# A change to a kernel

A Trainium2 kernel in Tile. Each change is traced through the code before it is run; then its result is given, and at the end why.

## The inputs

From the reference program:

~~~python
D_MODEL = 2048
BATCH = 1
SEQ = 256
DEPTH = 2
N_A_LAYERS = DEPTH // 2
N_B_LAYERS = DEPTH - N_A_LAYERS
SSM_GROUP = 16
SSM_GROUPS = D_MODEL // SSM_GROUP
SSM_STATE = 64
SCAN_CHUNK = 128
DT_MIN = 1e-3
DT_MAX = 1e-1
HEAD_DIM = 128
N_HEADS = D_MODEL // (2 * HEAD_DIM)
D_FF = 4 * D_MODEL
ROPE_THETA = 10000.0
Q_BLOCK = 128
EPS = 1e-6
LAMBDA_STD = 0.1
kernel_name = 's5_diffattn_yoco_hybrid'
_drawn_inputs = setup_inputs
def setup_inputs(seed: int = 0) -> dict:
    key = jax.random.key(seed)
    ks = jax.random.split(key, 32)
    f32 = jnp.float32
    D, G, N, P = D_MODEL, SSM_GROUPS, SSM_STATE, SSM_GROUP
    def nrm(k, shape, std):
        return jax.random.normal(k, shape, f32) * std
    def gain(k, shape):
        return 1.0 + 0.02 * jax.random.normal(k, shape, f32)
    n_idx = jnp.arange(N, dtype=f32)
    return {
        'x': jax.random.normal(ks[0], (BATCH, SEQ, D), f32),
        'mix_pre_g': gain(ks[1], (DEPTH, D)),
        'mix_post_g': gain(ks[2], (DEPTH, D)),
        'mlp_pre_g': gain(ks[3], (DEPTH, D)),
        'mlp_post_g': gain(ks[4], (DEPTH, D)),
        'ssm_w_in': nrm(ks[5], (N_A_LAYERS, D, D), D ** -0.5),
        'ssm_a_re': -0.5 + 0.01 * jax.random.normal(ks[6], (N_A_LAYERS, G, N), f32),
        'ssm_a_im': math.pi * n_idx + 0.01 * jax.random.normal(ks[7], (N_A_LAYERS, G, N), f32),
        'ssm_log_dt': jax.random.uniform(ks[8], (N_A_LAYERS, G), f32, math.log(DT_MIN), math.log(DT_MAX)),
        'ssm_b_re': nrm(ks[9], (N_A_LAYERS, G, N, P), (0.5 / P) ** 0.5),
        'ssm_b_im': nrm(ks[10], (N_A_LAYERS, G, N, P), (0.5 / P) ** 0.5),
        'ssm_c_re': nrm(ks[11], (N_A_LAYERS, G, P, N), (0.5 / N) ** 0.5),
        'ssm_c_im': nrm(ks[12], (N_A_LAYERS, G, P, N), (0.5 / N) ** 0.5),
        'ssm_d': nrm(ks[13], (N_A_LAYERS, D), 1.0),
        'ssm_w_glu': nrm(ks[14], (N_A_LAYERS, D, 2 * D), D ** -0.5),
        'kv_norm_g': gain(ks[15], (D,)),
        'w_kv': nrm(ks[16], (D, 2 * D), D ** -0.5),
        'attn_w_q': nrm(ks[17], (N_B_LAYERS, D, D), D ** -0.5),
        'lam_q1': nrm(ks[18], (N_B_LAYERS, HEAD_DIM), LAMBDA_STD),
        'lam_k1': nrm(ks[19], (N_B_LAYERS, HEAD_DIM), LAMBDA_STD),
        'lam_q2': nrm(ks[20], (N_B_LAYERS, HEAD_DIM), LAMBDA_STD),
        'lam_k2': nrm(ks[21], (N_B_LAYERS, HEAD_DIM), LAMBDA_STD),
        'attn_subln_g': gain(ks[22], (N_B_LAYERS, 2 * HEAD_DIM)),
        'attn_w_o': nrm(ks[23], (N_B_LAYERS, D, D), D ** -0.5),
        'mlp_w_up': nrm(ks[24], (DEPTH, D, D_FF), D ** -0.5),
        'mlp_w_down': nrm(ks[25], (DEPTH, D_FF, D), D_FF ** -0.5),
    }
def setup_inputs(seed=0):
    import zlib
    import numpy as np
    out = dict(_drawn_inputs(seed))
    spreads = {}
    factors = {'mix_pre_g': 3.195,
     'mix_post_g': 2.824,
     'mlp_pre_g': 3.263,
     'mlp_post_g': 3.559,
     'ssm_a_re': 8.0,
     'kv_norm_g': 4.644,
     'lam_k1': 8.0,
     'lam_q2': 8.0,
     'attn_subln_g': 6.137}
    for name, (base, spread) in spreads.items():
        noise = np.random.default_rng([zlib.crc32(name.encode()), seed]).standard_normal(out[name].shape)
        drawn = base * np.exp(spread * noise) if base else spread * noise
        out[name] = __import__('jax').numpy.asarray(drawn.astype(out[name].dtype))
    for name, factor in factors.items():
        out[name] = (out[name] * factor).astype(out[name].dtype)
    return out
~~~

## The kernel

This version passes the check below. Parts that the changes do not touch are left out, as marked.

~~~python
import math
from contextlib import ExitStack
import numpy as np
import concourse.bass as bass
import concourse.tile as tile
from concourse import mybir
from concourse.masks import make_identity
F32 = mybir.dt.float32
F32R = mybir.dt.float32r
I32 = mybir.dt.int32
AF = mybir.ActivationFunctionType
ALU = mybir.AluOpType
AX = mybir.AxisListType
PSUM = bass.MemoryType.PSUM
DRAM = bass.MemoryType.DRAM
MUL, ADD, SUB, MAX, MIN = ALU.mult, ALU.add, ALU.subtract, ALU.max, ALU.min
NP = 10
GLU = "6 7 8 9 0 1 15 2 14 3 13 4 12 5 11 10"
FINE = 512
NFINE = 6
GRP = 4
NADD = 5
GRPK = 4
ORDER = "P0 W W W W P1 W W W W D0 P2 D1 P3 W W W W D2 P4 D3 P5 W W W W D4 P6 D5 P7 D6 D7"
P = 128
D = 2048
L = 256
NT = D // P
G = 128
NS = 64
SG = 16
NH = 8
HD = 128
EPS = 1e-6
ROUND = 12582912.0
LAMBDA_INIT = 0.8 - 0.6 * math.exp(-0.3)
(G_MIXPRE0, G_MIXPOST0, G_MLPPRE0, G_MLPPOST0, G_MIXPRE1, G_MIXPOST1, G_MLPPRE1, G_MLPPOST1, G_KV) = range(9)
def trunk(tc, io, stop=None):
    nc = tc.nc
    V, S, T, GP = nc.vector, nc.scalar, nc.tensor, nc.gpsimd
    DMA = nc.sync
    cnt = [0]
    def nm(s):
        cnt[0] += 1
        return f"{s}_{cnt[0]}"
    def bc(ap, axis, n):
        a = ap.unsqueeze(axis)
        sh = list(a.shape)
        sh[axis] = n
        return a.broadcast_to(sh)
    def dview(ap, offset, dims):
        return bass.AP(ap.tensor, ap.offset + offset, dims)
    ctx = ExitStack()
    def pool(name, **kw):
        return ctx.enter_context(tc.tile_pool(name=name, **kw))
# ... lines 56 to 58 left out
    banks = {"m": pm_st.enter_context(tc.tile_pool(name="pm", bufs=4, space=PSUM))}
    def gbank():
        return pg.tile([P, 512], F32, name=nm("gb"), tag="g")
    def mbank():
        return banks["m"].tile([P, 512], F32, name=nm("mb"), tag="m")
    xa = cons.tile([P, NT // 2, 2 * L], F32R, name="xa")
    ident = cons.tile([P, P], F32, name="ident")
    ones = cons.tile([P, P], F32, name="ones")
    consts = cons.tile([P, 9 * NT + 8], F32, name="gains")
    gains, eps, rtok = consts[:, 0 : 9 * NT + 2], consts[:, 9 * NT + 2 : 9 * NT + 3], consts[:, 9 * NT + 4 : 9 * NT + 6]
    h = cons.tile([P, NT, L], F32, name="h")
    y = cons.tile([P, NT, L], F32, name="y")
    make_identity(nc, ident)
    V.memset(ones, 1.0)
    V.memset(eps, EPS)
    def gain(which, dt):
        return gains[:, which * NT + dt : which * NT + dt + 1]
    class Slots:
        def __init__(self):
            self.pools, self.n = {}, 0
        def set(self, name, p, k, first=False):
            if k and first:
                self.pools = {name: (p, k), **self.pools}
            elif k:
                self.pools[name] = (p, k)
            else:
                self.pools.pop(name, None)
            self.n = 0
        def next(self):
            order = [p for p, k in self.pools.values() for _ in range(k)]
            self.n += 1
            return order[(self.n - 1) % len(order)]
    def edge(p, n):
        p.tile([P, n // 4], F32, name=nm("edge"), bufs=1)
    raws, splits = Slots(), Slots()
    raws.set("main", pool("wr", bufs=2), 2)
    fine = [0]
    pinned = []
    mark = [None, None]
    def pin(skip, n):
        pinned[:] = [()] * skip + [[i.ins for i in mark]] * n
    def chunk(dram, split=True):
        raw = raws.next().tile([P, 2048], F32, name=nm("raw"), tag="raw")
        DMA.dma_start(raw, dram)
        if not split:
            return raw
        p = splits.next()
        hi = p.tile([P, 2048], F32R, name=nm("whi"), tag="whi")
        lo = p.tile([P, 2048], F32R, name=nm("wlo"), tag="wlo")
        n = 2048
        if fine[0] > 0:
            fine[0] -= 1
            n = FINE
        with ExitStack() as es:
            pin = pinned.pop(0) if pinned else ()
            for i in pin:
                es.enter_context(tc.issue_after(i))
            for c in range(0, 2048, n):
                S.copy(hi[:, c : c + n], raw[:, c : c + n])
                V.tensor_tensor(lo[:, c : c + n], raw[:, c : c + n], hi[:, c : c + n].bitcast(F32), op=SUB)
        return hi, lo
    late = {}
    def tmp(tag, n=L, bufs=None, pool_=None):
        return (pool_ or late["small"]).tile([P, n], F32, name=nm(tag), tag=tag, bufs=bufs)
    class Moving:
        def __init__(self, a, b):
            self.p = (a, b)
        def both(self, kt):
            return self.p[kt // 8][:, kt % 8, :]
        def hi(self, kt):
            return self.p[kt // 8][:, kt % 8, 0:L]
        def lo(self, kt):
            return self.p[kt // 8][:, kt % 8, L : 2 * L]
    def split_to(dst, dt, src):
        mark[0] = S.copy(dst.hi(dt), src)
        mark[1] = V.tensor_tensor(dst.lo(dt), src, dst.hi(dt).bitcast(F32), op=SUB)
    def gemm_b(jobs, x, kts, group=1, tail=1):
        i = 0
        while i < len(jobs):
            n = group if i == 0 else 1
            cur = jobs[i : i + n]
            one = [i + j >= len(jobs) - tail for j in range(len(cur))]
            i += n
            ws = [j[0]() for j in cur]
            pss = [gbank() for _ in cur]
            nk = len(kts)
            for ki, kt in enumerate(kts):
                for (hi, lo, off), ps, o in zip(ws, pss, one):
                    c = slice(off + ki * P, off + ki * P + P)
                    f, l = ki == 0, ki == nk - 1
                    if o:
                        T.matmul(ps[:, 0:L], hi[:, c], x.hi(kt), start=f, stop=False)
                        T.matmul(ps[:, 0:L], hi[:, c], x.lo(kt), start=False, stop=False)
                        T.matmul(ps[:, 0:L], lo[:, c], x.hi(kt), start=False, stop=l)
                    else:
                        T.matmul(ps, hi[:, c], x.both(kt), start=f, stop=False)
                        T.matmul(ps[:, L : 2 * L], lo[:, c], x.hi(kt), start=False, stop=l)
            for j, ps, o in zip(cur, pss, one):
                j[1]((ps, None if o else cross(ps)))
    def added(acc, out, other=None):
        ps, cr = acc
        if cr is None and other is None:
            S.copy(out, ps[:, 0:L])
        elif cr is None:
            V.tensor_tensor(out, ps[:, 0:L], other, op=ADD)
        elif other is None:
            V.tensor_tensor(out, ps[:, 0:L], cr, op=ADD)
        else:
            V.tensor_tensor(out, other, cr, op=ADD)
            V.tensor_tensor(out, out, ps[:, 0:L], op=ADD)
    def gemm_f32(jobs, x, nk):
        for get, ev in jobs:
            w, off = get()
            ps = gbank()
            for kt in range(nk):
                T.matmul(ps[:, 0:L], w[:, off + kt * P : off + kt * P + P], x[:, kt, :], start=(kt == 0), stop=(kt == nk - 1))
            ev((ps, None))
    def cross(ps):
        cr = tmp("cr", bufs=2)
        S.copy(cr, ps[:, L : 2 * L])
        return cr
    class SumSq:
        def __init__(self, which):
            self.g, self.n = which, 0
        def add(self, i, src):
            if self.n > 1:
                mark[1] = V.tensor_tensor(self.acc, self.acc, self.last, op=ADD)
            t = tmp("sq3" if self.n else "acc_sq", n=3 * L, bufs=1)[:, 0:L]
            mark[0] = S.activation(t, src, AF.Square)
            S.activation(src, src, AF.Copy, scale=gain(self.g, i))
            if self.n:
                self.last = t
            else:
                self.acc = t
            self.n += 1
        def mean_eps(self, n):
            ps = mbank()
            T.matmul(ps[:, 0:L], ones, self.acc, start=True, stop=False)
            T.matmul(ps[:, 0:L], ones, self.last, start=False, stop=True)
            return ps[:, 0:L], 1.0 / n
    class Sums3:
        def __init__(self, which):
            self.g, self.n = which, 0
        def add(self, i, src):
            if self.n > 1:
                mark[1] = V.tensor_tensor(self.acc, self.acc, self.last, op=ADD)
            t = tmp("sq3" if self.n else "acc_sq", n=3 * L, bufs=1)
            mark[0] = S.activation(t[:, 0:L], src, AF.Square)
            S.activation(src, src, AF.Copy, scale=gain(self.g, i))
            S.activation(t[:, L : 2 * L], src, AF.Square)
            V.tensor_tensor(t[:, 2 * L : 3 * L], src, h[:, i, :], op=MUL)
            if self.n:
                self.last = t
            else:
                self.acc = t
            self.n += 1
        def mean_eps(self, n):
            ps = mbank()
            T.matmul(ps[:, 0:L], ones, self.acc[:, 0:L], start=True, stop=False)
            T.matmul(ps[:, 0:L], ones, self.last[:, 0:L], start=False, stop=True)
            self.ps = mbank()
            T.matmul(self.ps, ones, self.acc[:, L : 3 * L], start=True, stop=False)
            T.matmul(self.ps, ones, self.last[:, L : 3 * L], start=False, stop=True)
            return ps[:, 0:L], 1.0 / n
        def of_h(self, r):
            t = tmp("t", bufs=2)
            V.tensor_tensor(t, self.ps[:, 0:L], r, op=MUL)
            V.scalar_tensor_tensor(t, self.ps[:, L : 2 * L], 2.0, t, op0=MUL, op1=ADD)
            V.tensor_tensor(t, t, r, op=MUL)
            V.tensor_tensor(late["hss"], late["hss"], t, op=ADD)
            V.tensor_scalar(late["hss"], late["hss"], 0.0, None, op0=MAX)
    class Known:
        def mean_eps(self, n):
            return late["hss"], 1.0 / n
    def rstd_of(sums):
        ps, scale = sums
        sd = tmp("rst", bufs=2, pool_=late["p"])
        S.activation(sd, ps, AF.Sqrt, bias=eps, scale=scale)
        r = tmp("rst", bufs=2, pool_=late["p"])
        V.reciprocal(r, sd)
        return r
    def rvar_of(sums):
        ps, scale = sums
        ms = tmp("rst", bufs=2, pool_=late["p"])
        V.tensor_scalar(ms, ps, scale, EPS, op0=MUL, op1=ADD)
        r = tmp("rst", bufs=2, pool_=late["p"])
        V.reciprocal(r, ms)
        return r
    def finish(r):
        banks = []
        for i in range(NADD):
            ps = mbank() if i < 2 else gbank()
            T.matmul(ps, ident, h[:, 2 * i : 2 * i + 2, :].rearrange("p j t -> p (j t)"), start=True, stop=False)
            banks.append(ps)
        for i in range(NT // 2):
            hv = h[:, 2 * i : 2 * i + 2, :]
            yv = y[:, 2 * i : 2 * i + 2, :]
            V.tensor_tensor(yv, yv, bc(r, 1, 2), op=MUL)
            if i < NADD:
                T.matmul(banks[i], ident, yv.rearrange("p j t -> p (j t)"), start=False, stop=True)
                S.copy(hv, banks[i].rearrange("p (j t) -> p j t", t=L))
            else:
                (V if i == NT // 2 - 1 else GP).tensor_tensor(hv, hv, yv, op=ADD)
            DMA.dma_start(io["out"][2 * i * P : 2 * i * P + 2 * P, :].rearrange("(j p) t -> p j t", p=P), hv)
    def post_norm(ss, outs):
        fine[0] = NFINE
        sums = ss.mean_eps(D)
        if outs is None:
            rp = late["hss"]
            sd = tmp("rst", bufs=2, pool_=late["p"])
            S.activation(sd, sums[0], AF.Sqrt, bias=eps, scale=sums[1])
            V.reciprocal(rp, sd)
            return finish(rp)
        r = rstd_of(sums)
        dt = 0
        for n in (1, 1) + (2,) * (NT // 2 - 1):
            hv, yv = h[:, dt : dt + n, :], y[:, dt : dt + n, :]
            V.tensor_tensor(yv, yv, bc(r, 1, n), op=MUL)
            V.tensor_tensor(hv, hv, yv, op=ADD)
            for i in range(dt, dt + n):
                for dst, gpre in outs[:1]:
                    pre(dst, i, gpre)
            dt += n
        ss.of_h(r)
        return Known()
    def pre(dst, dt, gpre):
        S.activation(dst.hi(dt), h[:, dt, :], AF.Copy, scale=gain(gpre, dt))
        V.scalar_tensor_tensor(dst.lo(dt), h[:, dt, :], gain(gpre, dt), dst.hi(dt).bitcast(F32), op0=MUL, op1=SUB)
    def s5():
        right = ExitStack()
        def rp(name, **kw):
            return right.enter_context(tc.tile_pool(name=name, side="right", **kw))
        zp = rp("z32", bufs=1)
        z32 = zp.tile([P, 8, L], F32, name="z32")
        rstd_tok = zp.tile([P, 2], F32, name="rstd_tok")
        sum_tok = zp.tile([P, 2], F32, name="sum_tok")
        tbs = ExitStack()
        tb = tbs.enter_context(tc.tile_pool(name="tb", bufs=1, side="right", reuse_waits="tile"))
        dr = rp("dr", bufs=1, space=DRAM)
        rot_scr = dr.tile([P, 2, 64, 32], F32, name="rot_scr")
        T1 = tb.tile([P, 9, G], F32, name="T1")
        T2 = tb.tile([P, 9, G], F32, name="T2")
        rho_n = tb.tile([P, 64], F32, name="rho_n")
        AR = tb.tile([P, 8, G], F32, name="AR")
        AI = tb.tile([P, 8, G], F32, name="AI")
        dd = tb.tile([P, 32, 2, SG], F32, name="dd")
        sg = ExitStack()
        ps_ = sg.enter_context(tc.tile_pool(name="sg", bufs=1, side="right", reuse_waits="tile"))
        def st(n=NS, tag=None):
            return ps_.tile([P, n], F32, name=nm("st"), tag=tag or nm("stt"))
        are, aim, ldt = st(), st(), st(1)
# ... lines 310 to 315 left out
        for q in range(4):
            parts = 4 if q == 0 else 1
            if q < 2:
                w = raws.next().tile([P, 2048], F32, name=nm("raw"), tag="raw")
# ... lines 320 to 329 left out
        def tt(o, a, b, op):
            V.tensor_tensor(o, a, b, op=op)
            return o
# ... lines 333 to 345 left out
        step = exp_acc(ldt, 1)
# ... lines 347 to 349 left out
        V.tensor_scalar(ex, lre, step, None, op0=MUL)
        V.tensor_scalar(th, aim, step, None, op0=MUL)
# ... lines 352 to 354 left out
        V.tensor_scalar(kf, t, ROUND, None, op0=SUB)
# ... lines 356 to 360 left out
        V.tensor_scalar(r, r, 0.5, None, op0=MUL)
# ... lines 362 to 366 left out
        V.scalar_tensor_tensor(sn, sn, 1.0, r, op0=ADD, op1=MUL)
# ... lines 368 to 370 left out
        V.tensor_scalar(cs, cs, 1.0, None, op0=ADD)
# ... lines 372 to 374 left out
        V.scalar_tensor_tensor(ui, sn, 2.0, cs, op0=MUL, op1=MUL)
        pw = ps_.tile([P, 9, 2, NS], F32, name="pw")
# ... lines 377 to 380 left out
        sa = ps_.tile([P, 9, NS], F32, name="sa")
        sb = ps_.tile([P, 9, NS], F32, name="sb")
        def cmul(o_re, o_im, ar, ai, br, bi, n):
            a, b = sa[:, 0:n, :], sb[:, 0:n, :]
            tt(a, ar, br, MUL)
            tt(b, ai, bi, MUL)
            tt(o_re, a, b, SUB)
            tt(a, ar, bi, MUL)
            tt(b, ai, br, MUL)
            tt(o_im, a, b, ADD)
        for src, n in ((1, 1), (2, 2), (4, 4)):
# ... lines 392 to 396 left out
        nai = ps_.tile([P, 8, NS], F32, name="nai")
        V.tensor_scalar(nai, pw[:, 0:8, 1, :], -1.0, None, op0=MUL)
        par = ps_.tile([P, 8, 2, 2, NS], F32, name="par")
# ... lines 400 to 402 left out
        for dst, o in ((AR, 0), (AI, 1)):
# ... lines 404 to 423 left out
        Bt = ps_.tile([P, 9, 3, NS], F32, name="Bt")
# ... lines 425 to 432 left out
        for dst, o in ((T1, 0), (T2, 1)):
# ... lines 434 to 439 left out
        for k in range(3):
# ... lines 441 to 450 left out
            else:
                u8 = ps_.tile([P, 3, 2, NS], F32, name="u8")
# ... lines 453 to 456 left out
        ps = mbank()
        for i in range(3):
            T.transpose(ps[:, i * P : i * P + P], u8[:, i].rearrange("p r n -> p (r n)"), ident)
        up = ps_.tile([P, 5, 2, 64], F32, name="up")
# ... lines 461 to 465 left out
        rot = ps_.tile([P, 2, 64, 32], F32, name="rot")
        ra = ps_.tile([P, 64, 16], F32, name="ra")
        rb = ps_.tile([P, 64, 16], F32, name="rb")
# ... lines 469 to 489 left out
        pat = ps_.tile([P, 2, SG], F32, name="pat")
        dskip = ps_.tile([P, 32, SG], F32, name="dskip")
# ... lines 492 to 496 left out
        V.tensor_tensor(dd, bc(dskip, 2, 2), bc(pat, 1, 32), op=MUL)
        sg.close()
        uns = ExitStack()
        un = uns.enter_context(tc.tile_pool(name="un", bufs=2, side="right", reuse_waits="tile"))
        rho_t = [un.tile([P, 2, 8, 32], F32, name=nm("rho"), tag=f"rho{i}", bufs=1) for i in range(2)]
        STt = [un.tile([P, 2, 2, 4, 32], F32, name=nm("STt"), tag=f"ST{i}", bufs=1) for i in range(2)]
# ... lines 503 to 505 left out
        Mt = [un.tile([P, 16, 8, SG], F32, name=nm("M"), tag=f"M{i}", bufs=1) for i in range(2)]
        E01 = [un.tile([P, 16, 3, SG], F32, name=nm("E01"), tag=f"E01{i}", bufs=1) for i in range(2)]
# ... lines 508 to 510 left out
        def ut(tag, shape, bufs=None):
            return un.tile([P] + list(shape), F32, name=nm(tag), tag=tag, bufs=bufs)
        us = {}
        z2 = Moving(xa, None)
        def token_stats():
            for e in range(2):
                xt = y[:, 8 * e : 8 * e + 8, :].rearrange("p a b -> p (a b)")
                DMA.dma_start(xt, io["x_tok"][:, e * D : e * D + D])
                S.activation(xt, xt, AF.Square, accum_out=sum_tok[:, e : e + 1])
            V.tensor_scalar(rstd_tok, sum_tok, 1.0 / D, EPS, op0=MUL, op1=ADD)
            S.activation(rstd_tok, rstd_tok, AF.Sqrt)
            V.reciprocal(rstd_tok, rstd_tok)
# ... lines 523 to 542 left out
        held = {}
        def prep(hh):
# ... lines 545 to 552 left out
            for jj in range(2):
# ... lines 554 to 561 left out
                E = ut("E", [8, P], bufs=3)
# ... lines 563 to 568 left out
                F = ut("F", [8, 9, SG], bufs=4)
# ... lines 570 to 583 left out
            M = Mt[par]
# ... lines 585 to 589 left out
        def data(hh):
# ... lines 591 to 622 left out
            ST = STt[par]
# ... lines 624 to 649 left out
        def x_sums():
            dg = late["p"].tile([P, 2, L], F32, name="dg", tag="rope", bufs=1)[:, :, 0:P]
            for e in range(2):
                S.mul(dg[:, e, :], ident, sum_tok[:, e : e + 1])
            o = late["hss"].rearrange("p (c t e) -> p t e c", t=4, e=2)
            for e in range(2):
                for th in range(4):
                    T.matmul(o[:, 3 - th, 1 - e, :], ones, dg[:, e, 32 * th : 32 * th + 32], start=True, stop=True)
        def glu(ss):
            acc_v = [y[:, i, :] for i in range(NP)]
            acc_g = [y[:, NT - 1 - i, :] if i < NT - NP else h[:, i + NT - NP, :] for i in range(NP)]
            def reload(k0, k1):
                GP.dma_start(h[:, k0:k1, :], io["xN"][:, k0 * L : k1 * L].rearrange("p (k t) -> p k t", t=L))
            def pair(i):
                full = i >= NP
                box = {}
                def get(vg):
                    if full:
                        return chunk(io["w_glu"][2 * i + 1 - vg]) + (0,)
                    if not box:
                        box["w"] = chunk(io["w_glu"][NP + i])
                    return box["w"][0:2] + (1024 * vg,)
                def ev_g(ps):
                    t = box["g"] = tmp("t", bufs=2)
                    if ps[1] is None:
                        S.activation(t, ps[0][:, 0:L], AF.Sigmoid)
                    else:
                        added(ps, t, None if full else acc_g[i])
                        S.activation(t, t, AF.Sigmoid)
                    if i == order[-1]:
                        S.activation(rstd_tok[:, 0:1], t[:, 0:1], AF.Sqrt)
                def ev_v(ps):
                    o = y[:, i, :].rearrange("p (c t) -> p t c", t=8)
                    if ps[1] is None:
                        t = ps[0][:, 0:L]
                    else:
                        t = tmp("t", bufs=2)
                        added(ps, t, None if full else acc_v[i])
                    V.tensor_tensor(o, t.rearrange("p (t c) -> p t c", c=32), box["g"].rearrange("p (t c) -> p t c", c=32), op=MUL)
                    ss.add(i, y[:, i, :])
                return [(lambda: get(1), ev_g), (lambda: get(0), ev_v)]
            first = []
            for i in range(NP):
                box = {}
                def get(vg, i=i, box=box):
                    if not box:
                        box["w"] = chunk(io["w_glu"][i], split=False)
                    return box["w"], 1024 * vg
                first.append((lambda f=get: f(0), lambda ps, i=i: added(ps, acc_v[i])))
                first.append((lambda f=get: f(1), lambda ps, i=i: added(ps, acc_g[i])))
            gemm_f32(first, z32, 8)
            x_sums()
            for k0 in (0, 4, 8):
                reload(k0, min(k0 + 4, 2 * (NT - NP)))
            raws.set("gx", gx, 2, first=True)
            splits.set("gx", gx, 2, first=True)
            for dt in range(8):
                split_to(z1, dt, z32[:, dt, :])
            order = [int(i) for i in GLU.split()]
            for n, i in enumerate(order):
                gemm_b(pair(i), zz, list(range(NT) if i >= NP else range(8, NT)), tail=2 if i == order[-1] else 0)
                if n == 2 * NP - NT - 1:
                    reload(2 * (NT - NP), NT)
        from itertools import chain
        ws = chain(*(w_in_block(b) for b in range(4)))
        for o in ORDER.split():
            if o == "W":
                next(ws)
            elif o[0] == "P":
                prep(int(o[1]))
            else:
                data(int(o[1]))
        uns.close()
        tbs.close()
        late["small"] = pool("small", bufs=2)
        wa = pool("wa", bufs=2)
        splits.set("main", wa, 2)
        late["p"] = pool("late", bufs=2)
        edge(late["p"], 32)
        late["xb"] = late["p"].tile([P, NT // 2, 2 * L], F32R, name="xb", bufs=1)
        z1 = Moving(late["xb"], None)
        zz = Moving(late["xb"], xa)
        pm_st.close()
        banks["m"] = pool("pm2", bufs=3, space=PSUM)
        late["hss"] = pool("ph", bufs=1, space=PSUM).tile([P, L], F32, name="hss")
        edge(rp("gxe", bufs=1), 64)
        gx = rp("gx", bufs=2, reuse_waits="tile")
        ss = Sums3(G_MIXPOST0)
        glu(ss)
        raws.set("gx", None, 0)
        splits.set("gx", None, 0)
        right.close()
        return ss
    def mlp(layer, x, a, r2_of, ss_out, group):
        for f in range(4):
            jobs = []
            for i in range(NT):
                def get(i=i, f=f):
                    return chunk(io[f"w_up{layer}"][f * NT + i]) + (0,)
                def ev(ps, i=i):
                    t = tmp("t", bufs=2)
                    if ps[1] is None:
                        src = ps[0][:, 0:L]
                        V.scalar_tensor_tensor(t, src, 0.0, r2_of(), op0=MAX, op1=MUL)
                        V.scalar_tensor_tensor(t, src, 0.0, t, op0=MAX, op1=MUL)
                    else:
                        added(ps, t)
                        V.scalar_tensor_tensor(t, t, 0.0, t, op0=MAX, op1=MUL)
                        V.tensor_tensor(t, t, r2_of(), op=MUL)
                    split_to(a, i, t)
                jobs.append((get, ev))
            gemm_b(jobs, x, list(range(NT)), group=group if f == 0 else 1)
            pin(1, 1)
            jobs = []
            for i in range(NT):
                def get(i=i, f=f):
                    return chunk(io[f"w_down{layer}"][f * NT + i]) + (0,)
                def ev(ps, i=i, f=f):
                    added(ps, y[:, i, :], y[:, i, :] if f else None)
                    if f == 3:
                        ss_out.add(i, y[:, i, :])
                jobs.append((get, ev))
            fine[0] = max(fine[0], 6)
            gemm_b(jobs, a, list(range(NT)))
    class Rope:
        def __init__(self, ss):
            self.ss = ss
            self.t = late["p"].tile([P, 2, L], F32, name="rope", tag="rope", bufs=1)
            DMA.dma_start(self.t, io["rope"].rearrange("p (i t) -> p i t", i=2))
            self.tok = None
        def ready(self):
            if self.tok is None:
                r = rstd_of(self.ss.mean_eps(D))
                self.cs, self.sn = self.t[:, 0, :], self.t[:, 1, :]
                V.tensor_tensor(self.cs, self.cs, r, op=MUL)
                V.tensor_tensor(self.sn, self.sn, r, op=MUL)
                ps = mbank()
                for i in range(2):
                    T.transpose(ps[:, i * P : i * P + P], r[:, i * P : i * P + P], ident)
                self.tok = rtok
                S.copy(self.tok, ps[:, 0 : 2 * P].rearrange("p (a b) -> p a b", b=P)[:, :, 0])
        def evac(self, acc, dst):
            self.ready()
            t = tmp("t", bufs=2)
            added(acc, t)
            m = tmp("t", bufs=2)
            V.tensor_tensor(m[0:64], t[64:128], self.sn[64:128], op=MUL)
            V.tensor_tensor(m[64:128], t[0:64], self.sn[0:64], op=MUL)
            V.tensor_tensor(t, t, self.cs, op=MUL)
            V.tensor_tensor(dst, t, m, op=ADD)
    def k_jobs(rope, kT):
        return [
            (lambda i=i: chunk(io["w_k"][i]) + (0,), lambda acc, i=i: rope.evac(acc, kT[:, i, :]))
            for i in range(NT)
        ]
    def attention(rope, kT, xkv, xq, o_s, pa):
        mask = pa.tile([P, P], F32, name="mask", bufs=1)
        lamv = pa.tile([P, 4, HD], F32, name="lamv", tag="osq", bufs=1)
        DMA.dma_start(mask, io["mask"])
        DMA.dma_start(lamv, dview(io["lamv"], 0, [[0, P], [HD, 4], [1, HD]]))
        d1 = pa.tile([P, 2], F32, name="d1", bufs=1)
        lp = pa.tile([P, 2, HD], F32, name="lp", tag="oo", bufs=2)
        V.tensor_tensor(lp, lamv[:, 0:2, :], lamv[:, 2:4, :], op=MUL)
        V.reduce_sum(d1, lp, axis=AX.X)
        S.activation(d1, d1, AF.Exp)
        lam = pa.tile([P, 1], F32, name="lam", bufs=1)
        V.scalar_tensor_tensor(lam, d1[:, 0:1], LAMBDA_INIT, d1[:, 1:2], op0=ADD, op1=SUB)
        gsub = pa.tile([P, 2], F32, name="gsub", bufs=1)
        V.tensor_scalar(gsub, gains[:, 9 * NT : 9 * NT + 2], 1.0 - LAMBDA_INIT, None, op0=MUL)
        for dt in range(NT):
            pre(xq, dt, G_MIXPRE1)
        scale = HD ** -0.5
        qts, pTs = {}, {}
        pend = []
        def softmax(hd):
            pr = []
            for m in range(2):
                qt = qts[2 * hd + m]
                kt_ = kT[:, 2 * hd + m, :]
                ps = mbank()
                T.matmul(ps[:, 0:P], qt[:, 0:P], kt_[:, 0:P], start=True, stop=True)
                T.matmul(ps[:, P : P + L], qt[:, P:L], kt_, start=True, stop=True)
                if m == 0:
                    s = pTs[hd] = pa.tile([P, 3 * P], F32, name=nm("pT"), tag=f"pT{hd}", bufs=1)
                else:
                    s = tmp("s", n=384, bufs=2, pool_=pa)
                V.tensor_tensor(s[:, 0:P], ps[:, 0:P], mask, op=ADD)
                V.tensor_tensor(s[:, 2 * P : 3 * P], ps[:, 2 * P : 3 * P], mask, op=ADD)
                S.copy(s[:, P : 2 * P], ps[:, P : 2 * P])
                mx = tmp("mx", n=2, bufs=2, pool_=pa)
                V.reduce_max(mx[:, 0:1], s[:, 0:P], axis=AX.X)
                V.reduce_max(mx[:, 1:2], s[:, P : 3 * P], axis=AX.X)
                V.tensor_scalar(mx, mx, -scale, None, op0=MUL)
                sm = tmp("sm", n=2, bufs=4, pool_=pa)
                S.activation(s[:, 0:P], s[:, 0:P], AF.Exp, bias=mx[:, 0:1], scale=scale, accum_out=sm[:, 0:1])
                S.activation(s[:, P : 3 * P], s[:, P : 3 * P], AF.Exp, bias=mx[:, 1:2], scale=scale, accum_out=sm[:, 1:2])
                V.reciprocal(sm, sm)
                if m == 1:
                    V.tensor_scalar(sm, sm, lam, None, op0=MUL)
# ... lines 849 to 854 left out
        def turn(hd, s1):
            pt = mbank()
            for i in range(3):
                T.transpose(pt[:, i * P : i * P + P], s1[:, i * P : i * P + P], ident)
            S.copy(s1, pt[:, 0 : 3 * P])
        def output(hd, v):
            pT = pTs[hd]
            po = mbank()
            for et in range(2):
                c = slice((hd % 2) * L + et * P, (hd % 2) * L + et * P + P)
                T.matmul(po[:, et * L : et * L + L], v[:, 0, c], pT[:, 0:L], start=True, stop=False)
                T.matmul(po[:, et * L + P : et * L + L], v[:, 1, c], pT[:, L : 3 * P], start=False, stop=True)
            sq = tmp("osq", n=512, bufs=1, pool_=pa)
            S.activation(sq, po, AF.Square)
            pn = mbank()
            for et in range(2):
                T.matmul(pn[:, 0:L], ones, sq[:, et * L : et * L + L], start=(et == 0), stop=(et == 1))
            rr = rstd_of((pn[:, 0:L], 1.0 / (2 * HD)))
            for et in range(2):
                oo = tmp("oo", bufs=2, pool_=pa)
                V.scalar_tensor_tensor(oo, po[:, et * L : et * L + L], gsub[:, et : et + 1], rr, op0=MUL, op1=MUL)
                split_to(o_s, 2 * hd + et, oo)
        jobs = []
        for i in range(NT):
            def ev(acc, i=i):
                qts[i] = tmp("qt", bufs=3, pool_=pa)
                while pend and i >= 2 * pend[0][0] + 5:
                    turn(*pend.pop(0))
                rope.evac(acc, qts[i])
                if i % 2 == 0 and i:
                    softmax(i // 2 - 1)
                if i == NT - 1:
                    softmax(NH - 1)
            jobs.append((lambda i=i: chunk(io["w_q"][i]) + (0,), ev))
        gemm_b(jobs, xq, list(range(NT)))
        while pend:
            turn(*pend.pop(0))
        for nb in range(4):
            pss = [gbank(), gbank()]
            for kq in range(4):
                hi, lo = chunk(io["w_v"][nb * 4 + kq])
                for k4 in range(4):
                    kt = 4 * kq + k4
                    c = slice(k4 * 512, k4 * 512 + 512)
                    for e in range(2):
                        xh = xkv.hi(kt)[:, e * P : e * P + P]
                        xl = xkv.lo(kt)[:, e * P : e * P + P]
                        T.matmul(pss[e], xh, hi[:, c], start=(kt == 0), stop=False)
                        T.matmul(pss[e], xh, lo[:, c], start=False, stop=False)
                        T.matmul(pss[e], xl, hi[:, c], start=False, stop=(kt == 15))
            v = pa.tile([P, 2, 512], F32, name=nm("v"), tag="v", bufs=2)
            for e in range(2):
                S.activation(v[:, e, :], pss[e], AF.Copy, scale=rope.tok[:, e : e + 1])
            for hd in (2 * nb, 2 * nb + 1):
                output(hd, v)
    def w_o(o_s):
        ss_o = Sums3(G_MIXPOST1)
        jobs = []
        for i in range(NT):
            def ev(acc, i=i):
                added(acc, y[:, i, :])
                ss_o.add(i, y[:, i, :])
            jobs.append((lambda i=i: chunk(io["w_o"][i]) + (0,), ev))
        gemm_b(jobs, o_s, list(range(NT)), group=2)
        return ss_o
    def r2_maker(ss):
        box = {}
        def f():
            if "r" not in box:
                box["r"] = rvar_of(ss.mean_eps(D))
            return box["r"]
        return f
    def dump(ap2d):
        n = ap2d.shape[1]
        DMA.dma_start(io["out"][0:P, 0:n], ap2d)
    def dump3(t):
        for dt in range(NT):
            DMA.dma_start(io["out"][dt * P : dt * P + P, :], t[:, dt, :])
    ss = s5()
    if stop == "mix0":
        dump3(y)
        ctx.close()
        return
    big1 = Moving(xa, late["xb"])
    def open_big(name):
        st = ExitStack()
        p = st.enter_context(tc.tile_pool(name=name, bufs=1, side="right", reuse_waits="tile"))
        x = Moving(*(p.tile([P, NT // 2, 2 * L], F32R, name=nm("x2")) for _ in range(2)))
        edge(p, 96)
        return st, x
    def with_extra(nb, name):
        st = ExitStack()
        edge(st.enter_context(tc.tile_pool(name=name + "e", bufs=1, side="right")), 32)
        splits.set("x", st.enter_context(tc.tile_pool(name=name, bufs=nb, side="right", reuse_waits="tile")), nb)
        st.callback(lambda: splits.set("x", None, 0))
        return st
    bs, big2 = open_big("big2a")
    ex = with_extra(3, "wb0")
    ss = post_norm(ss, [(big1, G_MLPPRE0)])
    if stop == "h1":
        dump3(h)
        ex.close()
        bs.close()
        ctx.close()
        return
    ss_m = Sums3(G_MLPPOST0)
    mlp(0, big1, big2, r2_maker(ss), ss_m, group=GRP)
    rope = Rope(None)
    rope.ss = post_norm(ss_m, [(big1, G_KV)])
    if stop == "h2":
        dump3(h)
        ex.close()
        bs.close()
        ctx.close()
        return
    kj = k_jobs(rope, y)
    gemm_b(kj[:5], big1, list(range(NT)), group=GRPK, tail=0)
    ex.close()
    bs.close()
    bs, big2 = open_big("big2b")
    ex = with_extra(1, "wb1")
    gemm_b(kj[5:], big1, list(range(NT)), tail=0)
    pa_st = ExitStack()
    pa = pa_st.enter_context(tc.tile_pool(name="pa", bufs=2, side="right", reuse_waits="tile"))
    attention(rope, y, big1, big2, big2, pa)
    pa_st.close()
    ex.close()
    ex = with_extra(3, "wb2")
    ss = w_o(big2)
    ss = post_norm(ss, [(big1, G_MLPPRE1)])
    if stop == "h3":
        dump3(h)
        ex.close()
        bs.close()
        ctx.close()
        return
    ss_m = SumSq(G_MLPPOST1)
    mlp(1, big1, big2, r2_maker(ss), ss_m, group=GRP)
    post_norm(ss_m, None)
    ex.close()
    bs.close()
    ctx.close()
def lay_b(w, f=1):
    K, N = w.shape
    a = w.reshape(f, NT, P, N // P, P).transpose(0, 3, 2, 1, 4)
    return np.ascontiguousarray(a).reshape(f * (N // P), P, 2048)
def lay_a(w):
    N = w.shape[1]
    a = w.reshape(4, 4, P, N // 512, 512).transpose(3, 0, 2, 1, 4)
    return np.ascontiguousarray(a).reshape(N // 512 * 4, P, 2048)
def col(g):
    return g.reshape(-1, P).T
# ... lines 1007 to 1050 left out
def kernel(**inputs):
# ... lines 1052 to 1057 left out
    for name, a in lay.items():
        arrays[f"in_{name}_dram"] = a
        io[name] = nc.dram_tensor(f"in_{name}_dram", a.shape, mybir.dt.from_np(a.dtype), kind="ExternalInput").ap()
    io["out"] = nc.dram_tensor("out_0_dram", (D, L), F32, kind="ExternalOutput").ap()
# ... lines 1062 to 1066 left out
~~~

## The check

Each version is built for the chip and then run in the instruction-level simulator with its race detector on. The run must end, and the outputs must be finite and agree with the reference within bounds. A version can fail by a data race, a semaphore race, a deadlock, NaN or inf, wrong values, a read of memory that it has not written, or a refusal by the build. The simulator fills memory that was never written with NaN and refuses most reads of bytes that still belong to an earlier tile. Tile gives a tile its slot at its first write; tiles of one tag take their slots in the order in which the code first writes them, while other ready work may be reordered; a deadlock over slots is found when the kernel is built.

## Change 1, to the kernel above

~~~diff
--- before.py
+++ after.py
@@ -20,6 +20,7 @@
 NFINE = 6
 GRP = 4
 NADD = 5
+FILL = 3, 2
 GRPK = 4
 ORDER = "P0 W W W W P1 W W W W D0 P2 D1 P3 W W W W D2 P4 D3 P5 W W W W D4 P6 D5 P7 D6 D7"
 P = 128
@@ -95,8 +96,14 @@
     fine = [0]
     pinned = []
     mark = [None, None]
-    def pin(skip, n):
-        pinned[:] = [()] * skip + [[i.ins for i in mark]] * n
+    ends = [None]
+    def pin(skip, *steps):
+        pinned[:] = [()] * skip + [[[i.ins for i in b] for b in a] for a in steps]
+    def behind(*ins):
+        es = ExitStack()
+        for i in ins:
+            es.enter_context(tc.issue_after(i))
+        return es
     def chunk(dram, split=True):
         raw = raws.next().tile([P, 2048], F32, name=nm("raw"), tag="raw")
         DMA.dma_start(raw, dram)
@@ -109,11 +116,9 @@
         if fine[0] > 0:
             fine[0] -= 1
             n = FINE
-        with ExitStack() as es:
-            pin = pinned.pop(0) if pinned else ()
-            for i in pin:
-                es.enter_context(tc.issue_after(i))
-            for c in range(0, 2048, n):
+        pin = pinned.pop(0) if pinned else ()
+        for k, c in enumerate(range(0, 2048, n)):
+            with behind(*(pin[min(k, len(pin) - 1)] if pin else ())):
                 S.copy(hi[:, c : c + n], raw[:, c : c + n])
                 V.tensor_tensor(lo[:, c : c + n], raw[:, c : c + n], hi[:, c : c + n].bitcast(F32), op=SUB)
         return hi, lo
@@ -143,13 +148,20 @@
             pss = [gbank() for _ in cur]
             nk = len(kts)
             for ki, kt in enumerate(kts):
+                if ki == 0 and n > 1:
+                    for (hi, lo, off), ps in zip(ws, pss):
+                        T.matmul(ps[:, 0:L], hi[:, off : off + P], x.hi(kt), start=True, stop=False)
+                        T.matmul(ps[:, L : 2 * L], lo[:, off : off + P], x.hi(kt), start=True, stop=False)
+                    for (hi, lo, off), ps in zip(ws, pss):
+                        T.matmul(ps[:, L : 2 * L], hi[:, off : off + P], x.lo(kt), start=False, stop=False)
+                    continue
                 for (hi, lo, off), ps, o in zip(ws, pss, one):
                     c = slice(off + ki * P, off + ki * P + P)
                     f, l = ki == 0, ki == nk - 1
                     if o:
                         T.matmul(ps[:, 0:L], hi[:, c], x.hi(kt), start=f, stop=False)
                         T.matmul(ps[:, 0:L], hi[:, c], x.lo(kt), start=False, stop=False)
-                        T.matmul(ps[:, 0:L], lo[:, c], x.hi(kt), start=False, stop=l)
+                        ends[0] = T.matmul(ps[:, 0:L], lo[:, c], x.hi(kt), start=False, stop=l)
                     else:
                         T.matmul(ps, hi[:, c], x.both(kt), start=f, stop=False)
                         T.matmul(ps[:, L : 2 * L], lo[:, c], x.hi(kt), start=False, stop=l)
@@ -177,51 +189,63 @@
         cr = tmp("cr", bufs=2)
         S.copy(cr, ps[:, L : 2 * L])
         return cr
-    class SumSq:
-        def __init__(self, which):
-            self.g, self.n = which, 0
-        def add(self, i, src):
+    class Sums:
+        def __init__(self, which, three=True):
+            self.g, self.n, self.three = which, 0, three
+        def add(self, i, src, of=None):
+            w = 3 * L if self.three else L
             if self.n > 1:
                 mark[1] = V.tensor_tensor(self.acc, self.acc, self.last, op=ADD)
-            t = tmp("sq3" if self.n else "acc_sq", n=3 * L, bufs=1)[:, 0:L]
-            mark[0] = S.activation(t, src, AF.Square)
-            S.activation(src, src, AF.Copy, scale=gain(self.g, i))
+            t = tmp("sq3" if self.n else "acc_sq", n=3 * L, bufs=1)[:, 0:w]
+            mark[0] = S.activation(t[:, 0:L], src if of is None else of, AF.Square)
             if self.n:
                 self.last = t
             else:
                 self.acc = t
             self.n += 1
-        def mean_eps(self, n):
-            ps = mbank()
-            T.matmul(ps[:, 0:L], ones, self.acc, start=True, stop=False)
-            T.matmul(ps[:, 0:L], ones, self.last, start=False, stop=True)
-            return ps[:, 0:L], 1.0 / n
-    class Sums3:
-        def __init__(self, which):
-            self.g, self.n = which, 0
-        def add(self, i, src):
-            if self.n > 1:
-                mark[1] = V.tensor_tensor(self.acc, self.acc, self.last, op=ADD)
-            t = tmp("sq3" if self.n else "acc_sq", n=3 * L, bufs=1)
-            mark[0] = S.activation(t[:, 0:L], src, AF.Square)
-            S.activation(src, src, AF.Copy, scale=gain(self.g, i))
-            S.activation(t[:, L : 2 * L], src, AF.Square)
-            V.tensor_tensor(t[:, 2 * L : 3 * L], src, h[:, i, :], op=MUL)
-            if self.n:
-                self.last = t
+            def rest():
+                S.activation(src, src if of is None else of, AF.Copy, scale=gain(self.g, i))
+                if self.three:
+                    S.activation(t[:, L : 2 * L], src, AF.Square)
+                    V.tensor_tensor(t[:, 2 * L : 3 * L], src, h[:, i, :], op=MUL)
+            if i == NT - 1:
+                self.rest = rest
             else:
-                self.acc = t
-            self.n += 1
-        def mean_eps(self, n):
-            ps = mbank()
-            T.matmul(ps[:, 0:L], ones, self.acc[:, 0:L], start=True, stop=False)
-            T.matmul(ps[:, 0:L], ones, self.last[:, 0:L], start=False, stop=True)
-            self.ps = mbank()
-            T.matmul(self.ps, ones, self.acc[:, L : 3 * L], start=True, stop=False)
+                rest()
+        def scale(self):
+            s, r = mbank(), mbank()
+            def fill(n):
+                for _ in range(n):
+                    T.matmul(r[:, L : L + P], ident, ones, start=True, stop=True)
+            def sums(src, last):
+                for e in range(2):
+                    i = T.matmul(s[:, e : e + 1], src[:, e * P : e * P + P], ones[:, 0:1], start=not last, stop=last)
+                return i
+            with behind(ends[0].ins):
+                fill(FILL[0])
+                i = sums(self.acc, False)
+            with behind(i.ins):
+                i = sums(self.last, True)
+            with behind(i.ins):
+                fill(FILL[1])
+            rt = late["p"].tile([P, 4], F32, name=nm("rt"), tag="rt", bufs=1)
+            self.root = S.activation(rt[:, 0:2], s[:, 0:2], AF.Sqrt, bias=eps, scale=1.0 / D)
+            V.reciprocal(rt[:, 2:4], rt[:, 0:2])
+            for e in range(2):
+                i = T.matmul(r[:, e * P : e * P + P], rt[:, 2 + e : 3 + e].broadcast_to([P, P]), ident, start=True, stop=True)
+            if self.three:
+                self.ps = mbank()
+                with behind(i.ins):
+                    T.matmul(self.ps, ones, self.acc[:, L : 3 * L], start=True, stop=False)
+            return r[:, 0:L]
+        def end(self):
+            self.rest()
             T.matmul(self.ps, ones, self.last[:, L : 3 * L], start=False, stop=True)
-            return ps[:, 0:L], 1.0 / n
         def of_h(self, r):
             t = tmp("t", bufs=2)
+            rs = tmp("rst", bufs=2, pool_=late["p"])
+            S.copy(rs, r)
+            r = rs
             V.tensor_tensor(t, self.ps[:, 0:L], r, op=MUL)
             V.scalar_tensor_tensor(t, self.ps[:, L : 2 * L], 2.0, t, op0=MUL, op1=ADD)
             V.tensor_tensor(t, t, r, op=MUL)
@@ -260,30 +284,39 @@
             else:
                 (V if i == NT // 2 - 1 else GP).tensor_tensor(hv, hv, yv, op=ADD)
             DMA.dma_start(io["out"][2 * i * P : 2 * i * P + 2 * P, :].rearrange("(j p) t -> p j t", p=P), hv)
-    def post_norm(ss, outs):
+    def post_norm(ss, outs, late_split):
         fine[0] = NFINE
-        sums = ss.mean_eps(D)
+        r = ss.scale()
         if outs is None:
-            rp = late["hss"]
-            sd = tmp("rst", bufs=2, pool_=late["p"])
-            S.activation(sd, sums[0], AF.Sqrt, bias=eps, scale=sums[1])
-            V.reciprocal(rp, sd)
-            return finish(rp)
-        r = rstd_of(sums)
-        dt = 0
-        for n in (1, 1) + (2,) * (NT // 2 - 1):
-            hv, yv = h[:, dt : dt + n, :], y[:, dt : dt + n, :]
-            V.tensor_tensor(yv, yv, bc(r, 1, n), op=MUL)
-            V.tensor_tensor(hv, hv, yv, op=ADD)
-            for i in range(dt, dt + n):
-                for dst, gpre in outs[:1]:
-                    pre(dst, i, gpre)
-            dt += n
+            ss.rest()
+            return finish(r)
+        def ym(dt, n):
+            return V.tensor_tensor(y[:, dt : dt + n, :], y[:, dt : dt + n, :], bc(r, 1, n), op=MUL)
+        def hm(dt, n):
+            return V.tensor_tensor(h[:, dt : dt + n, :], h[:, dt : dt + n, :], y[:, dt : dt + n, :], op=ADD)
+        ym(0, 1)
+        i = hm(0, 1)
+        with behind(i.ins):
+            i = ym(1, 1)
+        hi0, lo0 = pre(outs[0], 0, outs[1])
+        with behind(lo0.ins):
+            h1 = hm(1, 1)
+        hi1, lo1 = pre(outs[0], 1, outs[1])
+        step = [(hi1, lo1)]
+        pin(3, [(ss.root, h1)] + step if late_split else [], step)
+        with behind(hi1.ins, lo1.ins):
+            ss.end()
+            for dt in range(2, NT, 2):
+                ym(dt, 2)
+                hm(dt, 2)
+                for k in (dt, dt + 1):
+                    mark[:] = pre(outs[0], k, outs[1])
         ss.of_h(r)
         return Known()
     def pre(dst, dt, gpre):
-        S.activation(dst.hi(dt), h[:, dt, :], AF.Copy, scale=gain(gpre, dt))
-        V.scalar_tensor_tensor(dst.lo(dt), h[:, dt, :], gain(gpre, dt), dst.hi(dt).bitcast(F32), op0=MUL, op1=SUB)
+        a = S.activation(dst.hi(dt), h[:, dt, :], AF.Copy, scale=gain(gpre, dt))
+        b = V.scalar_tensor_tensor(dst.lo(dt), h[:, dt, :], gain(gpre, dt), dst.hi(dt).bitcast(F32), op0=MUL, op1=SUB)
+        return a, b
     def s5():
         right = ExitStack()
         def rp(name, **kw):
@@ -734,7 +767,7 @@
         late["hss"] = pool("ph", bufs=1, space=PSUM).tile([P, L], F32, name="hss")
         edge(rp("gxe", bufs=1), 64)
         gx = rp("gx", bufs=2, reuse_waits="tile")
-        ss = Sums3(G_MIXPOST0)
+        ss = Sums(G_MIXPOST0)
         glu(ss)
         raws.set("gx", None, 0)
         splits.set("gx", None, 0)
@@ -759,7 +792,7 @@
                     split_to(a, i, t)
                 jobs.append((get, ev))
             gemm_b(jobs, x, list(range(NT)), group=group if f == 0 else 1)
-            pin(1, 1)
+            pin(1, [mark])
             jobs = []
             for i in range(NT):
                 def get(i=i, f=f):
@@ -802,7 +835,7 @@
             (lambda i=i: chunk(io["w_k"][i]) + (0,), lambda acc, i=i: rope.evac(acc, kT[:, i, :]))
             for i in range(NT)
         ]
-    def attention(rope, kT, xkv, xq, o_s, pa):
+    def attention(rope, kT, xkv, xq, o_s, pa, joined):
         mask = pa.tile([P, P], F32, name="mask", bufs=1)
         lamv = pa.tile([P, 4, HD], F32, name="lamv", tag="osq", bufs=1)
         DMA.dma_start(mask, io["mask"])
@@ -816,8 +849,9 @@
         V.scalar_tensor_tensor(lam, d1[:, 0:1], LAMBDA_INIT, d1[:, 1:2], op0=ADD, op1=SUB)
         gsub = pa.tile([P, 2], F32, name="gsub", bufs=1)
         V.tensor_scalar(gsub, gains[:, 9 * NT : 9 * NT + 2], 1.0 - LAMBDA_INIT, None, op0=MUL)
-        for dt in range(NT):
-            pre(xq, dt, G_MIXPRE1)
+        with behind(*joined):
+            for dt in range(NT):
+                pre(xq, dt, G_MIXPRE1)
         scale = HD ** -0.5
         qts, pTs = {}, {}
         pend = []
@@ -908,12 +942,15 @@
             for hd in (2 * nb, 2 * nb + 1):
                 output(hd, v)
     def w_o(o_s):
-        ss_o = Sums3(G_MIXPOST1)
+        ss_o = Sums(G_MIXPOST1)
         jobs = []
         for i in range(NT):
             def ev(acc, i=i):
-                added(acc, y[:, i, :])
-                ss_o.add(i, y[:, i, :])
+                if acc[1] is None:
+                    ss_o.add(i, y[:, i, :], of=acc[0][:, 0:L])
+                else:
+                    added(acc, y[:, i, :])
+                    ss_o.add(i, y[:, i, :])
             jobs.append((lambda i=i: chunk(io["w_o"][i]) + (0,), ev))
         gemm_b(jobs, o_s, list(range(NT)), group=2)
         return ss_o
@@ -950,17 +987,18 @@
         return st
     bs, big2 = open_big("big2a")
     ex = with_extra(3, "wb0")
-    ss = post_norm(ss, [(big1, G_MLPPRE0)])
+    ss = post_norm(ss, (big1, G_MLPPRE0), True)
     if stop == "h1":
         dump3(h)
         ex.close()
         bs.close()
         ctx.close()
         return
-    ss_m = Sums3(G_MLPPOST0)
+    ss_m = Sums(G_MLPPOST0)
     mlp(0, big1, big2, r2_maker(ss), ss_m, group=GRP)
     rope = Rope(None)
-    rope.ss = post_norm(ss_m, [(big1, G_KV)])
+    rope.ss = post_norm(ss_m, (big1, G_KV), False)
+    joined = [i.ins for i in mark]
     if stop == "h2":
         dump3(h)
         ex.close()
@@ -976,21 +1014,21 @@
     gemm_b(kj[5:], big1, list(range(NT)), tail=0)
     pa_st = ExitStack()
     pa = pa_st.enter_context(tc.tile_pool(name="pa", bufs=2, side="right", reuse_waits="tile"))
-    attention(rope, y, big1, big2, big2, pa)
+    attention(rope, y, big1, big2, big2, pa, joined)
     pa_st.close()
     ex.close()
     ex = with_extra(3, "wb2")
     ss = w_o(big2)
-    ss = post_norm(ss, [(big1, G_MLPPRE1)])
+    ss = post_norm(ss, (big1, G_MLPPRE1), True)
     if stop == "h3":
         dump3(h)
         ex.close()
         bs.close()
         ctx.close()
         return
-    ss_m = SumSq(G_MLPPOST1)
+    ss_m = Sums(G_MLPPOST1, three=False)
     mlp(1, big1, big2, r2_maker(ss), ss_m, group=GRP)
-    post_norm(ss_m, None)
+    post_norm(ss_m, None, False)
     ex.close()
     bs.close()
     ctx.close()
~~~

### Trace

1. The hunks, in order.
- `FILL = 3, 2` is a new constant. `pin` now stores lists per split step, `behind` wraps `issue_after`, and `ends` holds a matmul.
- `chunk` applies one pin entry per split piece (`whi`, `wlo`).
- `gemm_b`: for `n > 1` and `ki == 0`, three matmuls per group go to halves of bank `ps`. `ends[0]` records the last tail matmul.
- `Sums` replaces `SumSq` and `Sums3`, on tags `acc_sq` and `sq3` (bufs=1). `rest` is deferred for `i == NT - 1`.
- `scale`: banks `s` and `r` of tag `m`, tile `rt` [P,4], and a third bank `self.ps`.
- `end` holds the deferred work. `of_h` copies `r` to SBUF.
- `post_norm` gets a hand-ordered start, pins and a `late_split` argument. `pre` returns its two instructions.
- `attention` places `pre` behind `joined`. `w_o` squares directly from PSUM in the tail job. The callers change to match.

2. `pin`/`chunk`. With FINE=512 there are 4 pieces, k=0..3, and `pin[min(k, len(pin) - 1)]` stays in range. An empty entry `[]` is falsy and gives `()`. `pin(1, [mark])` becomes `[[[S, V]]]` for one step, as before. `pin(3, A, step)` leaves three chunks free, pins the fourth on `(ss.root, h1)` for piece 0 and on `(hi1, lo1)` afterwards, and pins the fifth on `step`. With group 4 the first matmuls wait for four chunks and x; x does not wait for the chunks. No loop arises there.

3. `gemm_b`, first step with n=4. Does the second `start=True` harm the first? `ps` is [P,512] F32, 2 KiB, one whole bank. Matmul one sets the bits of columns 0:256. Matmul two, on columns 256:512, also has `start=True`; the Trainium skill's PSUM page says such a flag clears the bits of the whole bank in the quadrants written, leaving the data. After it only 256:512 is marked. At ki=1, `T.matmul(ps, hi[:, c], x.both(kt), start=f, stop=False)` with f False overwrites columns 0:256. The ki=0 product hi·x.hi, one sixteenth of the contraction, is lost. By that page this is a value fault.

4. `sums` in `scale`. For `self.acc`, e=0 then e=1 both carry `start=True` in bank `s`. The e=1 start clears column 0's bit. For `self.last`, e=0 has start False and overwrites column 0. Tokens 0..127 keep only the last tile's sum of squares. This is a second value fault.

5. Operands in `scale`. `src[:, e*P:e*P+P]` as lhsT and `ones[:, 0:1]` give [128,1]. The broadcast lhsT `rt` [P,P] times `ident` gives each token's rstd in every row. `r[:, e*P...]` starts and stops at once, so clearing bits leaves its data intact. The fill goes to `r[:, L:L+P]`, which nobody reads.

`ym` has one PSUM input, `r`; `of_h` copies `r` first, so its multiply also has one. GpSimd in `finish` touches only `hv` and `yv`, both SBUF.

6. `m` slots (bufs=3). `s`, `r` and `self.ps` take three. In `finish`, `banks[0]` takes the third, and `banks[1]` waits for `s`, whose last reader is `self.root`. That closes without a cycle.

7. `ends[0]` before its first use: `glu` ends with `tail=2`, which takes the `if o` branch, so it is set.

8. `Sums.add`: is `i == NT - 1` always the last add? In `mlp` and `w_o`, i runs 0..15, so yes. In `glu` the calls come from `order = 6 7 8 9 0 1 15 2 14 3 13 4 12 5 11 10`, with `ss.add(i, y[:, i, :])`. Index 15 is the seventh of sixteen.

9. The trips by hand.
- i=6: n=0, the tile is `acc_sq` and `rest()` runs at once.
- i=7: n=1, the first `sq3`, complete.
- i=8: n=2, `acc += last`, then a new `sq3` in the single slot.
- i=15: n=6, `acc += last`, then a new `sq3` tile, here T15. Only `t[:, 0:L]` is written. `self.rest` keeps the closure over T15 and does not run.
- i=2: n=7, `V.tensor_tensor(self.acc, self.acc, self.last, op=ADD)` reads all 768 columns of T15. Columns 256:768 have no writer before this read and still hold the previous `sq3` tile's bytes. Then a further `sq3` tile, T2, is requested.
- i=10: the last tile, T10, becomes `self.last`, and its `rest()` runs at once.

10. When does T15 leave the slot? A release depends on all of a tile's accessors. `ss.end()` calls `self.rest()`, whose `S.activation(t[:, L : 2 * L], src, AF.Square)` and following VectorE multiply write T15. So T15's release lies behind those writes. T2's first write, its Square, needs the same slot because bufs=1.

11. Could those late writes run early? `ss.end()` is inside `with behind(hi1.ins, lo1.ins)`, so the Square on ScalarE is behind `hi1`. `hi1` reads h tile 1 from `hm(1, 1)`, which reads `ym(1, 1)`, which reads `r`. `r` comes from `rt`, from `s`, from `sums(self.last, True)`, which reads T10. T10 is first written only after T2 and the rest have passed through the one `sq3` slot. T2 waits for T15's release. The chain closes on itself: T2 → T15 release → late Square → hi1 → r → s → T10 → T2. No reordering breaks it, because every link is data, slot or an explicit edge.

12. Remaining places. `w_o`: the tail add with `of` squares PSUM, and `rest` writes `y[:, 15]` with the Copy from PSUM before `ym` reads it; `end()` precedes the loop's `ym(14, 2)`. In the last norm, `ss.rest()` precedes `finish`. `rt` is 16 bytes per partition; no space sum is made here. The left-out parts of `attention` and `data` do not bear on this cycle.

13. Weighing. There are four faults: the slot cycle on `sq3`, the read of T15's unwritten columns, and the two lost accumulations. All are certain in the code. The cycle is over slots and is met while the kernel is built, before the simulator could see the stale read or a wrong number. The forecast is a deadlock at build; the stale read in `glu` would be next if the build let it through.

Verdict before the run: it deadlocks (chance of passing: 2 in 100).

### Result

The version deadlocked.

~~~text
DeadlockException: Deadlock detected!
Tile sq3_444_2944 (needed by I-2945, InstActivation from kernel.py::200) is waiting for a slot of tag 'sq3' of pool 'small' (bufs=1); all of that tag's slots are held by sq3_434_2889.
Tile raw_579_3989 (needed by I-3990, InstDMACopy from kernel.py::109) is waiting for a slot of tag 'raw' of pool 'wr' (bufs=2); all of that tag's slots are held by raw_556_3752, raw_573_3936.
If the tiles on a line above must be live at the same time, raise bufs= for their tag or give some of them another tag.
  line 1100, in kernel: with _tile.TileContext(nc) as tc:
~~~

## Why change 1 failed

Another version passed the same check. Against the failing version:

~~~diff
--- before.py
+++ after.py
@@ -151,7 +151,7 @@
                 if ki == 0 and n > 1:
                     for (hi, lo, off), ps in zip(ws, pss):
                         T.matmul(ps[:, 0:L], hi[:, off : off + P], x.hi(kt), start=True, stop=False)
-                        T.matmul(ps[:, L : 2 * L], lo[:, off : off + P], x.hi(kt), start=True, stop=False)
+                        T.matmul(ps[:, L : 2 * L], lo[:, off : off + P], x.hi(kt), start=False, stop=False)
                     for (hi, lo, off), ps in zip(ws, pss):
                         T.matmul(ps[:, L : 2 * L], hi[:, off : off + P], x.lo(kt), start=False, stop=False)
                     continue
@@ -208,7 +208,7 @@
                 if self.three:
                     S.activation(t[:, L : 2 * L], src, AF.Square)
                     V.tensor_tensor(t[:, 2 * L : 3 * L], src, h[:, i, :], op=MUL)
-            if i == NT - 1:
+            if self.n == NT:
                 self.rest = rest
             else:
                 rest()
@@ -219,7 +219,7 @@
                     T.matmul(r[:, L : L + P], ident, ones, start=True, stop=True)
             def sums(src, last):
                 for e in range(2):
-                    i = T.matmul(s[:, e : e + 1], src[:, e * P : e * P + P], ones[:, 0:1], start=not last, stop=last)
+                    i = T.matmul(s[:, e : e + 1], src[:, e * P : e * P + P], ones[:, 0:1], start=not last and e == 0, stop=last and e == 1)
                 return i
             with behind(ends[0].ins):
                 fill(FILL[0])
~~~

The message names tag `sq3` of pool `small` (bufs=1), so a tile waits for a slot whose holder never releases. Tiles of one tag are first written in code order, and a slot is released only after all accessors of its tile.

`Sums.add` defers work under `if i == NT - 1`. `glu` adds in the order `6 7 8 9 0 1 15 2 ...`, so index 15 is the seventh of sixteen adds. Its tile takes the one slot. Its later accessors, in `rest`, are created in `end()`, behind `hi1` and `lo1`. Those need `r`, which needs `sums(self.last, True)`, whose tile belongs to the last add, i=10. The add of i=2 needs the slot before that, so the cycle closes. The pair sq3_444_2944 and sq3_434_2889 is likely the tiles of i=2 and i=15, the waiting instruction being the Square. The `raw` line is likely a consequence: splits stuck behind the same cycle.

`if self.n == NT:` defers only the sixteenth add, since `self.n += 1` stands above it. No later `sq3` tile then needs the slot inside that norm. This cures the cycle, and also the add that read columns 256:768 of a tile before `rest` wrote them. The rule comes from Tile's slot behaviour and the message; the order comes from `GLU`. In the passing kernel `Sums3.add` did all its writes at once.

On a chip. The build stops while the instructions are being ordered, so no program exists and nothing reaches a chip.

The trace in hindsight. The forecast was right, by the real cause. Steps 8 to 11 decided it: index 15 as the seventh add, and the chain from the late Square back to the slot. Recounted: n=6 at i=15, n=7 at i=2, 768 columns in the add, three `m` slots.

The unwritten read of step 9 goes with the same repaired line. The lost products of step 3 and the cleared bit of step 4 were not run; the PSUM page supports both. The passing version has neither: it uses `start=False` for the second half, and `start=not last and e == 0` in `sums`. Step 12 leans lightly on left-out lines when it sets `attention` and `data` aside.

To carry over. When a change defers a tile's last writes by loop index, check the order in which each caller passes that index. With bufs=1, a deferred access must not depend on a later tile of the same tag.
